# A change to a kernel

A Trainium2 kernel in raw Bass. Each change is traced through the code before it is run; then its result is given, and at the end why.

## The inputs

From the reference program:

~~~python
D_MODEL = 1024
BATCH = 1
SEQ = 1024
DEPTH = 1
DEC_BATCH = 8
DEC_SEQ = 4
PAST_LEN = 4096
PAGE_SIZE = 128
LRU_WIDTH = 768
LRU_BLOCKS = 12
LRU_BLOCK = LRU_WIDTH // LRU_BLOCKS
CONV_W = 4
RG_C = 8.0
SSM_WIDTH = 512
SSM_GROUP = 16
SSM_GROUPS = SSM_WIDTH // SSM_GROUP
SSM_STATE = 64
ATTN_HEADS = 12
HEAD_DIM = 64
ATTN_WIDTH = ATTN_HEADS * HEAD_DIM
DILATED_GROUPS = ((128, 1), (512, 4), (2048, 16))
W_MAX = max(w for w, _ in DILATED_GROUPS)
Q_BLOCK = 128
N_BRANCH = 3
D_FF = 4 * D_MODEL
IN_COLS = LRU_WIDTH + SSM_WIDTH + 3 * ATTN_WIDTH + N_BRANCH * D_MODEL
SPLITS = (LRU_WIDTH, LRU_WIDTH + SSM_WIDTH, LRU_WIDTH + SSM_WIDTH + ATTN_WIDTH,
          LRU_WIDTH + SSM_WIDTH + 2 * ATTN_WIDTH, LRU_WIDTH + SSM_WIDTH + 3 * ATTN_WIDTH)
RMS_EPS = 1e-6
NEG_INF = -1e30
kernel_name = 'hybrid_rglru_s5_dilated_attn_decode_step'
~~~

The reference program's inputs, by name, type and shape:

~~~text
x_prompt: float32 [1, 1024, 1024]
x_sample: float32 [8, 4, 1024]
state_conv: float32 [1, 8, 3, 768]
state_lru: float32 [1, 8, 768]
state_ssm_re: float32 [1, 8, 32, 64]
state_ssm_im: float32 [1, 8, 32, 64]
cache_k: float32 [1, 8, 2048, 12, 64]
cache_v: float32 [1, 8, 2048, 12, 64]
norm_pre_mix: float32 [1, 1024]
norm_post_mix: float32 [1, 1024]
norm_pre_mlp: float32 [1, 1024]
norm_post_mlp: float32 [1, 1024]
w_in: float32 [1, 1024, 6656]
conv_w: float32 [1, 4, 768]
conv_b: float32 [1, 768]
lru_wr: float32 [1, 12, 64, 64]
lru_br: float32 [1, 12, 64]
lru_wi: float32 [1, 12, 64, 64]
lru_bi: float32 [1, 12, 64]
lru_lambda: float32 [1, 768]
ssm_lambda_re: float32 [1, 32, 64]
ssm_lambda_im: float32 [1, 32, 64]
ssm_log_dt: float32 [1, 32]
ssm_b_re: float32 [1, 32, 64, 16]
ssm_b_im: float32 [1, 32, 64, 16]
ssm_c_re: float32 [1, 32, 16, 64]
ssm_c_im: float32 [1, 32, 16, 64]
ssm_d: float32 [1, 32, 16]
glu_w: float32 [1, 512, 1024]
glu_b: float32 [1, 1024]
w_proj_a: float32 [1, 768, 1024]
w_proj_b: float32 [1, 512, 1024]
w_proj_c: float32 [1, 768, 1024]
w_out: float32 [1, 1024, 1024]
mlp_w1: float32 [1, 1024, 4096]
mlp_w2: float32 [1, 4096, 1024]
~~~

## The kernel

This version passes the check below. Parts that the changes do not touch are left out, as marked.

~~~python
from contextlib import ExitStack
import numpy as np
import concourse.bass as bass
from concourse import mybir
F32 = mybir.dt.float32
F32R = mybir.dt.float32r
ALU = mybir.AluOpType
ACT = mybir.ActivationFunctionType
P = 128
D = 1024
KD = D // P
T = 1024
NB, TS = 8, 4
NS = NB * TS
N = T + NS
NBLK, BLK = 3, (T + NS) // 3
LRU, S5W, AW, DFF = 768, 512, 768, 4096
HEADS, HD = 12, 64
HP = HEADS // 2
CW = 4
G, GC, NST = 32, 16, 64
J = G // 2
L = 8
C = T // L
EPS = 1e-6
W_MAX = 2048
GROUPS = ((128, 1), (512, 4), (2048, 16))
NEAR = 512
# ... lines 29 to 40 left out
FCH = 4
NCH = DFF // P // FCH
# ... lines 43 to 53 left out
UPS = list(range(2, NCH))
SUPER = [1, 2, 3, 0]
T_NAMES = ["11", "t1", "t2", "22", "t3", "21", "t4"]
UP_ORDER = [("11", "11"), ("s1", "t1"), ("s2", "t2"), ("s3", "t3"), ("s4", "22"), ("12", "21"), ("22", "t4")]
DOWN_ORDER = [("11", "11"), ("s2", "t2"), ("s3", "t3"), ("22", "t4"), ("s1", "t1"), ("s4", "22"), ("12", "21")]
NP = len(T_NAMES)
E_DOWN = NP * len(UPS)
E_ALL = E_DOWN + 2 * NP * len(SUPER)
# ... lines 62 to 68 stand in the diff
OUT_BANKS = 6
OWN_HIGH = KD + 4
# ... lines 71 to 87 left out
QUADS, ROUNDS = NB // 4, HP * NB // 4
# ... lines 89 to 130 left out
    first = 0
# ... lines 132 to 135 left out
    return max(m for m, w, q, first in members(g) if first <= j)
# ... lines 137 to 140 left out
def wait(eng, sem, value):
    if isinstance(value, int) and value <= 0:
        return
    eng.wait_ge(sem, value)
class Steps:
    def __init__(self, eng, sem):
        self.eng, self.sem, self.n, self.base = eng, sem, 0, 0
# ... lines 148 to 168 left out
        self.sem, self.left = sem, left
def past(eng, r, n):
    if n > 0:
        eng.wait_ge(r.sem, r.left + n)
def hybrid_layer(nc, t):
    v, s, pe = nc.vector, nc.scalar, nc.tensor
    with ExitStack() as ctx:
# ... lines 176 to 181 left out
        w_raw = own("w_raw", [P, 2, KD * P])
# ... lines 183 to 185 left out
        stage = own("stage", [P, 2, N])
        ident = own("ident", [P, P])
        ones = own("ones", [P, P])
# ... lines 189 to 193 left out
        ROW = 4 * N
# ... lines 195 to 199 left out
        def at(area, off, name, shape, dt=F32):
# ... lines 201 to 225 left out
        QB, KH = 4096, FCH * HALF * 4
# ... lines 227 to 233 left out
        def quad(area, off, name):
            return at(area, off, name, [P, KD * P])[:]
        q_b = [{"11": w_raw[:, 0], "22": w_raw[:, 1], "12": quad("B", 0, "q12"), "21": quad("B", QB, "q21"),
# ... lines 237 to 243 left out
        spare = (at("B", 8 * ROW, "spare_hi", [P, KD, P], F32R)[:], at("B", 8 * ROW + QB, "spare_lo", [P, KD, P], F32R)[:])
        def slot(e):
            return spare if e == SPARE else slots[e % 3]
        def sum_of(name):
# ... lines 248 to 255 stand in the diff
        o_t["t1"] = o_t["12"]
        sums = [at("A", n * KH, f"sum{n}", [P, FCH, HALF]) for n in range(4)] + [at("R", n * KH, f"sum{n + 4}", [P, FCH, HALF]) for n in range(3)]
        quadrant = {(0, 0): sums[6], (0, 1): sums[5], (1, 0): sums[3], (1, 1): sums[2]}
        down_op = [operand_pair("A", 8 * ROW + 4 * n * ROW, f"do{n}") for n in range(2)]
        t_raw = [at("B", 4 * ROW + n * KH, f"t_raw{n}", [P, FCH, HALF]) for n in range(2)]
        RES_AT = [4 * ROW + k * ROW for k in range(4)] + [12 * ROW + 2 * QB + k * ROW for k in range(2)] + [QB + k * ROW for k in range(2)]
        res_rows = [at("B", off, f"res_y{k}", [P, N]) for k, off in enumerate(RES_AT)]
        j_t = {"11": stage[:, 0], "22": stage[:, 1]}
        for n, name in enumerate(("12", "21")):
            j_t[name] = at("B", 12 * ROW + 2 * QB + n * ROW, "j_" + name, [P, N])[:]
# ... lines 266 to 278 stand in the diff
        def own_row(q, k):
# ... lines 280 to 286 stand in the diff
                self.sum = at(area, AREA // 2 + 2 * ROW, name + "_sum", [P, N])
                self.rs = at(area, AREA // 2 + 3 * ROW, name + "_rs", [P, N])
                self.rstd = at(area, AREA // 2 + 4 * ROW, name + "_rstd", [P, N])
# ... lines 290 to 319 left out
        pre_rstd = own("pre_rstd", [P, N])
# ... lines 321 to 327 left out
        for n in range(2):
            off = 97312 + n * 1344
# ... lines 330 to 335 left out
        bias = at("BR", 14336, "bias", [P, T])
# ... lines 337 to 354 left out
        ps = ctx.enter_context(nc.psum_tensor("ps", [P, 8, 512], F32))
        def banks(x):
            return ps[:, 4 * x:4 * x + 4, 0:QUART]
# ... lines 358 to 364 stand in the diff
            return ps[:, 3 * b:3 * b + 3, 0:BLK]
        w_loaded = sems("w_loaded", 2)
# ... lines 367 to 374 left out
        class NormSems:
            def __init__(self, name, tiles):
                self.t = tiles
                self.sq = sem(name + "_sq")
                self.added = sem(name + "_added")
                self.sum = sem(name + "_sum")
                self.rs = sem(name + "_rs")
                self.h = sem(name + "_h")
                if name in ("n_in", "n_pre"):
                    self.hi = sem(name + "_hi")
                    self.lo = sem(name + "_lo")
        n_in = NormSems("n_in", t_in)
        n_mix, n_pre, n_ff = (NormSems(x, t_late) for x in ("n_mix", "n_pre", "n_ff"))
# ... lines 388 to 398 left out
        lam_e, lam_a = sem("lam_e"), sem("lam_a")
# ... lines 400 to 406 left out
        sa_zero, sa_q, sa_vt, sa_vn, sa_s, sa_masked, sa_nb, sa_p, sa_t, sa_pt, sa_pv, sa_norm, sa_ot, sa_o = (
            sem("sa_" + x) for x in ("zero", "q", "vt", "vn", "s", "masked", "nb", "p", "t", "pt", "pv", "norm", "ot", "o"))
# ... lines 409 to 418 left out
        x2_done, x2_in, y_done, y_out = (sem(x) for x in ("x2_done", "x2_in", "y_done", "y_out"))
        go = sem("go")
        last_mm, last_kept, last_rows, y_own = sem("last_mm"), sem("last_kept"), sem("last_rows"), sem("y_own")
# ... lines 422 to 430 left out
        t_out = [Resumed(toep_in[1], 16 * L * (S5_N // 2)), Resumed(const_in, 80)]
        w_sum, w_high, w_low = Resumed(sa_zero, 1), Resumed(sa_q, 1), Resumed(sa_vt, 1)
        w_low_two = Resumed(sa_norm, ROUNDS)
        entry, kept_act, kept_dve = Resumed(sa_vn, 1), Resumed(us_zero, 1), Resumed(lam_e, 1)
        t_made, x_made = Resumed(lam_a, 1), Resumed(d5p, 1)
        squared, y22_made = Resumed(sa_pt, ROUNDS), Resumed(sa_ot, ROUNDS)
        x_high, x_low = Resumed(d5, 2), Resumed(a5, 4)
# ... lines 438 to 443 stand in the diff
            return (x[0:P * G * C].rearrange("(x g n) -> x g n", x=P, g=G),
                    x[P * G * C:].rearrange("(r n) -> r n", n=NS))
# ... lines 446 to 453 left out
        def _(sy):
            def weights(i):
                for b in range(2):
                    wait(sy, w_split[b], i)
                    src = t["w"].rearrange("(i b) p k -> i b p k", b=2)
                    src = src[i, b] if isinstance(i, int) else src[bass.ds(i, 1), b].rearrange("a p k -> p (a k)")
                    sy.dma_start(w_raw[:, b], src).then_inc(w_loaded[b], 16)
# ... lines 461 to 492 left out
            def toep_load(c):
# ... lines 494 to 496 left out
                for tau in range(L):
                    off = (L - 1 - tau) * GC
# ... lines 499 to 684 left out
            def plain_store(n):
                sy.wait_ge(hid_f, n + 1)
                c, low, k = n // FCH, n % FCH < 2, n // FCH * N + n % 2 * HALF
                for half in range(2):
                    to = hp_d[c][:, n % 2 * HALF:(n % 2 + 1) * HALF] if low and half else h_d[T_NAMES.index(
                        "11" if low else "2" + str(half + 1))][:, k:k + HALF]
                    sy.dma_start(to, stage[:, 1, half * HALF:(half + 1) * HALF]).then_inc(h_out.sem, 16)
            def up_quad(g, name):
                first = up_tile(UPS[g]) + (2 if name[0] == "2" else 0)
                c = (int(name[1]) - 1) * FCH * P
                to = up_source(g, name)
                sem = quad_in[g % 2 if name == "22" else 0][name]
                sy.dma_start(to.rearrange("p (t k) -> p t k", t=2),
# ... lines 698 to 704 stand in the diff
                                 ).then_inc(quad_in[u][name].sem, 16)
            def t_store(g, name):
                c = UPS[g]
                if name[0] == "t":
                    past(sy, t_made, 4 * g + ("t3", "t1", "t2", "t4").index(name) + 1)
                else:
                    past(sy, squared, 4 * g + ("22", "12", "11", "21").index(name) + 1)
                src = o_11[g % 2] if name == "11" else o_t[name]
                sy.dma_start(h_d[NP * (c // 2) + T_NAMES.index(name)][:, c % 2 * N:(c % 2 + 1) * N], src
                             ).then_inc(t_out[name in MADE_B].sem, 16)
# ... lines 715 to 726 left out
            def t_load(j):
                n = NP * SUPER[j // NP] + T_NAMES.index(DOWN_ORDER[j % NP][1])
                past(sy, t_low, j - 1)
                sy.dma_start(t_raw[j % 2][:].rearrange("p k n -> p (k n)"), h_d[n]).then_inc(t_raw_in[j % 2].sem, 16)
# ... lines 731 to 738 left out
            for g in range(len(UPS)):
# ... lines 740 to 751 left out
                past(sy, w_low, NP * g + 6)
                next_quad(g + 1, "12")
# ... lines 754 to 768 stand in the diff
                past(sy, h_out, 32 * STD)
                if c:
                    past(sy, t_out[1], 16 * (4 * JOB + 4 * c))
                else:
                    stored_t(JOB)
# ... lines 774 to 786 stand in the diff
                    if j + 2 < NP * len(SUPER):
                        if (j + 2) % NP == 0:
                            m = (j + 2) // NP
                            if m + 1 < len(SUPER):
                                stored_t(2 * (m + 1))
# ... lines 792 to 798 stand in the diff
                            if i == 2:
                                past(sy, w_sum, w0 + 5 + u)
                                down_quad(n + 1, u, "11")
# ... lines 802 to 804 left out
                            if i == 5:
                                past(sy, w_low_two, l0 + 2 * 3 + u + 1 - E_DOWN)
                                down_quad(n + 1, u, "22")
# ... lines 808 to 817 stand in the diff
                    if own_row(q, k):
                        sy.wait_ge(y_own, OWN_ROWS.index(k) + 1)
                    else:
                        sy.wait_ge(y_done, rows_added(q, k + 1))
                    sy.dma_start(t["y"][:, k, last_piece(q)], res_rows[k][:, last_piece(q)]).then_inc(y_out, 16)
            sy.wait_ge(y_out, 16 * KD * LAST_P)
        @block.gpsimd
        def _(pool):
            pool.memset(zeros[:], 0.0).then_inc(w_zero, 1)
            pool.wait_ge(w_zero, 1)
            def low_of(i, b):
                pool.wait_ge(w_half, 2 * i + b + 1)
                pool.tensor_tensor(w_lo[:, b].rearrange("p k m -> p (k m)"), w_raw[:, b],
                                   w_hi[:, b].rearrange("p k m -> p (k m)").bitcast(F32), ALU.subtract).then_inc(w_split[b], 1)
            def split(i, b, used, skip=0, to=None):
                pool.wait_ge(*used)
                pool.wait_ge(w_loaded[b], 16 * (i + 1))
                hi, lo = (w.rearrange("p k m -> p (k m)") for w in (to or (w_hi[:, b], w_lo[:, b])))
                pool.tensor_tensor(hi.rearrange("p (a m) -> p a m", a=2), w_raw[:, b].rearrange("p (a m) -> p a m", a=2), zeros[:].unsqueeze(1).broadcast_to([P, 2, KD * P // 2]), ALU.add).then_inc(w_half, 1)
                pool.wait_ge(w_half, 2 * i + (b + 1 - skip))
                pool.tensor_tensor(lo, w_raw[:, b], hi.bitcast(F32), ALU.subtract).then_inc(w_split[b], 1)
# ... lines 839 to 868 left out
            for n in range(4):
                hi, lo = first_w[n]
# ... lines 871 to 876 left out
            def low(e, src):
                hi, lo = (w.rearrange("p k m -> p (k m)") for w in slot(e))
                past(pool, w_high, e + 1)
                pool.tensor_tensor(lo, src, hi.bitcast(F32), ALU.subtract).then_inc(w_low.sem, 1)
            def total(to, a, b, op):
                pool.tensor_tensor(to, a, b, op).then_inc(w_sum.sem, 1)
# ... lines 883 to 905 left out
            def quads_in(eng, n, u, name):
# ... lines 907 to 909 left out
                elif name == "22":
                    seen = 16 * (len(UPS) // 2)
                past(eng, quad_in[u][name], seen + 32 * (n + 1))
# ... lines 913 to 925 stand in the diff
                        past(pool, entry, E_DOWN)
                    total(q["s2"], q["s1"], q["11"], ALU.subtract)
# ... lines 928 to 934 stand in the diff
                    total(q_b[u]["s2"], q_b[u]["12"], q_b[u]["s2"], ALU.subtract)
            pool.wait_ge(x2_in, 16 * KD)
            for q in range(LAST_P):
                for k in range(KD):
                    if not own_row(q, k):
# ... lines 940 to 942 left out
                        pool.tensor_tensor(y, y, ff_tmp[n % 4], ALU.add).then_inc(y_done, 1)
        @block.scalar
        def _(act):
            step = Steps(act, act_own)
            def squares(n, src, ready):
                for k in range(KD):
                    ready(k)
                    wait(act, n.added, k - 1)
                    s.activation(n.t.sq[:, k % 2], src[:, k], ACT.Square).then_inc(n.sq, 1)
            def root(n):
                act.wait_ge(n.sum, 1)
                s.activation(blocks(n.t.rs[:]), pset(0), ACT.Sqrt, bias=EPS, scale=1.0 / D).then_inc(n.rs, 1)
# ... lines 955 to 1200 left out
            def unit(n, src):
                act.wait_ge(hid_z, n + 1)
                past(act, h_out, 32 * n)
                s.activation(stage[:, 1], src, ACT.Square).then_inc(hid_f, 1)
            def x_high_part(name, src):
                n = X_OPS.index(name)
                past(act, x_made, {"11": 1, "22": 2, "21": 4, "t3": 5, "t1": 6, "t2": 7, "t4": 8}[name])
                s.activation(up_op[name][0][:].rearrange("p k n -> p (k n)"), xq[src][:].rearrange("p k n -> p (k n)"),
                             ACT.Copy).then_inc(x_high.sem, 1)
            def entry_high(e):
                if e == SPARE:
                    past(act, w_low_two, E_ALL - 2 * NP + 2 * 2 + 2 - E_DOWN)
                elif e >= 3:
                    past(act, entry, e - 2)
                if e < E_DOWN:
                    g, name = e // NP, UP_ORDER[e % NP][0]
                    src = up_source(g, name)
                    if name[0] == "s":
                        past(act, w_sum, 4 * g + {"s1": 1, "s2": 2, "s3": 3, "s4": 4}[name])
                    else:
                        past(act, quad_in[g % 2 if name == "22" else 0][name], 16 * ((g // 2 if name == "22" else g) + 1))
# ... lines 1222 to 1228 stand in the diff
                        seen = 16 * (len(UPS) // 2 if name == "22" else (0 if u else len(UPS)))
                        past(act, quad_in[u][name], seen + 32 * (n + 1))
                s.activation(slot(e)[0].rearrange("p k m -> p (k m)"), src, ACT.Copy).then_inc(w_high.sem, 1)
            def t_high_part(j):
                past(act, t_raw_in[j % 2], 16 * (j // 2 + 1))
                past(act, entry, E_DOWN + 2 * (j - 1) if j >= 2 else E_DOWN - NP + 2 + j)
                s.activation(down_op[j % 2][0][:].rearrange("p k n -> p (k n)"), t_raw[j % 2][:].rearrange("p k n -> p (k n)"),
                             ACT.Copy).then_inc(t_high.sem, 1)
            def keep(g, name, x):
# ... lines 1238 to 1242 left out
                s.activation(four(o_11[g % 2] if name == "11" else o_t[name]), banks(x), ACT.Copy).then_inc(kept_act.sem, 1)
            def square(g, name):
# ... lines 1245 to 1250 left out
                s.activation(x, x, ACT.Square).then_inc(squared.sem, 1)
# ... lines 1252 to 1281 left out
            for e in range(E_ALL):
                past(act, entry, e + 1 if e < E_ALL - 2 * 2 else 0)
                if e < E_DOWN:
# ... lines 1285 to 1322 stand in the diff
            step = Steps(dve, dve_own)
            def tt(out, a, b, op):
# ... lines 1325 to 1327 left out
            def add_square(n, k):
                dve.wait_ge(n.sq, k + 1)
                wait(dve, n.added, k)
                if k == 0:
                    v.tensor_copy(n.t.sum[:], n.t.sq[:, 0]).then_inc(n.added, 1)
                else:
                    v.tensor_tensor(n.t.sum[:], n.t.sum[:], n.t.sq[:, k % 2], ALU.add).then_inc(n.added, 1)
# ... lines 1335 to 1337 left out
            def inverse_root(n):
                dve.wait_ge(n.rs, 1)
                step(v.reciprocal(n.t.rstd[:], n.t.rs[:]))
            def normed_parts(n, src, gain):
                for k in range(KD + 1):
                    if k < KD:
                        wait(dve, n.lo, k - 1)
# ... lines 1345 to 1791 left out
            def scaled(tile, b, uses):
                dve.wait_ge(mm_ready[b], uses + 1)
                wait(dve, hid_f, tile)
                got = pset(b) if tile < FCH else ps[:, 4 * b:4 * b + 3, 0:BLK]
# ... lines 1796 to 1815 left out
            def x_low_part(name, src):
                past(dve, x_high, X_OPS.index(name) + 1)
                hi, lo = up_op[name]
# ... lines 1819 to 1842 left out
            def t_low_part(j):
                past(dve, t_high, j + 1)
                hi, lo = down_op[j % 2]
                v.tensor_tensor(flat(lo), flat(t_raw[j % 2]), flat(hi).bitcast(F32), ALU.subtract).then_inc(t_low.sem, 1)
            def ps_add(e, g, to, other):
                past(dve, entry, e + 1)
                past(dve, kept_act, 2 * g + 2)
                v.tensor_tensor(four(to), four(other), banks(e % 2), ALU.add).then_inc(kept_dve.sem, 1)
                past(dve, kept_dve, 5 * g + e % NP - 1)
            def t_part(n, to, a, b, op):
                v.tensor_tensor(to, a, b, op).then_inc(t_made.sem, 1)
                past(dve, t_made, n)
            past(dve, x_low, NP)
            def low(e):
# ... lines 1857 to 1863 stand in the diff
                past(dve, t_out[1], 16 * 4 * g)
                ps_add(e + 2, g, o12, o11)
                ps_add(e + 3, g, o21, o12)
# ... lines 1867 to 1949 stand in the diff
                v.reciprocal(rstd_ps, ff_rs).then_inc(n_ff.h, 1)
                dve.wait_ge(n_ff.h, q + 1)
# ... lines 1952 to 1959 stand in the diff
                    dve.wait_ge(y_own, OWN_ROWS.index(k) + 1)
                else:
# ... lines 1962 to 1987 stand in the diff
        @block.tensor
        def _(te):
            def product(i, b, kts, dst, w0, hi, lo, ready, uses, tick=None):
# ... lines 1991 to 2002 left out
            def nothing(k):
                pass
# ... lines 2005 to 2237 left out
            def out_tile(q, pos):
# ... lines 2239 to 2245 left out
                hi, lo = out_w[n]
# ... lines 2247 to 2296 left out
            for b in range(2):
                te.wait_ge(w_split[b], P_MLP + 2)
                te.wait_ge(mm_free[b], USES[P_MLP] + 1)
                hi, lo = up_w[b]
# ... lines 2301 to 2308 left out
            for n in range(FCH, STD):
# ... lines 2310 to 2314 left out
                for k in range(KD):
                    for part, (w, y) in enumerate(((w_hi, mop_hi), (w_hi, mop_lo), (w_lo, mop_hi))):
                        for q in range(NBLK):
                            mm = pe.matmul(ps[:, 4 * b + q, 0:BLK], w[:, b, k], y[:, k, piece(q)],
                                           start=(k == 0 and part == 0), stop=(k == KD - 1 and part == 2))
# ... lines 2320 to 2335 stand in the diff
                                       y[:, k, q % 2 * QUART:(q % 2 + 1) * QUART],
                                       start=(k == 0 and part == 0), stop=(k == FCH - 1 and part == 2))
                mm.then_inc(last_mm, 1)
# ... lines 2339 to 2347 left out
            for g in range(len(UPS)):
                for i, (_, name) in enumerate(UP_ORDER):
# ... lines 2350 to 2359 left out
                    strassen(e, up_op[name], e % 2).then_inc(entry.sem, 1)
            for n in range(len(SUPER)):
                for i in range(NP):
                    j = NP * n + i
                    past(te, t_low, j + 1)
                    if n == len(SUPER) - 1 and i >= NP - 2:
                        for z in range(2):
                            q = 2 * (i - NP + 2) + z
                            for u in range(2):
                                past(te, w_low_two, 2 * j + u + 1)
                                for m in range(2):
# ... lines 2371 to 2383 stand in the diff
def _tiles(w):
    k, m = w.shape
# ... lines 2386 to 2391 left out
def kernel(**inputs):
# ... lines 2393 to 2426 left out
    rows = np.concatenate([np.arange(W_MAX - NEAR, W_MAX),
# ... lines 2428 to 2437 left out
    arrays = dict(
# ... lines 2439 to 2453 left out
        bias=_log_count(T - P + np.arange(P)[:, None] - np.arange(T)[None, :]),
# ... lines 2455 to 2469 left out
    got = run_bass_kernel_spmd(nc, [feed], core_ids=[0]).results[0]
    y, keep, ya, p_ssm, s_ssm = (np.asarray(got["out_" + k]) for k in outs)
    y = y.transpose(2, 1, 0).reshape(N, D)
    def kept(row, tiles, cols):
        return np.moveaxis(keep[row:row + tiles, :, cols], 2, 0).reshape(-1, tiles * P)
# ... lines 2475 to 2489 left out
~~~

## The check

Each version is built for the chip and then run in the instruction-level simulator with its race detector on. The run must end, and the outputs must be finite and agree with the reference within bounds. A version can fail by a data race, a semaphore race, a deadlock, NaN or inf, wrong values, a read of memory that it has not written, or a refusal by the build. The simulator fills memory that was never written with NaN and refuses most reads of bytes that still belong to an earlier tile. The race detector takes semaphore waits and drains, with what follows from them, as order. Queue order serves between TensorE's matmuls and transposes, except in the row-tile case below; on another engine it does not order a compute instruction's write after an earlier compute instruction's read, whatever the distance. It also counts as data races, when nothing orders them, two engines on one PSUM bank and 32-partition quadrant, reads included; two matmuls from different row tiles of one tiling mode into one bank and quadrant; and two Pool instructions in which different Q7 cores both read or both write the same 16 partitions, the cores being counted from each operand's start partition. A wait on an engine's compute instruction covers its earlier compute instructions. Most reads of SBUF or PSUM bytes last written under another tensor's name are refused, padding included.

## Change 1, to the kernel above

~~~diff
--- before.py
+++ after.py
@@ -62,7 +62,7 @@
 SPARE = E_ALL - 1
 HALF, QUART = N // 2, N // 4
 LAST_P, LAST_B = 4, N // 4
-LAST_BANKS = 5
+LAST_BANKS = 4
 LAST_COLS = [(1, 0), (1, 1), (0, 0), (0, 1)]
 OWN_ROWS = [1, 4, 6]
 OUT_ORDER = [list(range(KD))] * 2 + [[2, 3, 0, 1, 4, 5, 6, 7]]
@@ -248,8 +248,13 @@
             return {"s3": "21", "s4": "s1"}.get(name, name)
         def up_source(g, name):
             return q22_odd if name == "22" and g % 2 else q_b[0][sum_of(name)]
-        def down_source(u, name):
-            return q_b[u][{"s3": "21", "s4": "s2"}.get(name, name)]
+        r_first = dict(q_b[1])
+        for name, off in (("11", 4 * ROW), ("21", 4 * ROW + QB), ("22", 6 * ROW)):
+            r_first[name] = quad("A", off, "r_first" + name)
+        def quads(n, u):
+            return r_first if (n, u) == (0, 1) else q_b[u]
+        def down_source(n, u, name):
+            return quads(n, u)[{"s3": "21", "s4": "s2"}.get(name, name)]
         o_t = {"22": stage[:, 1]}
         for n, name in enumerate(("12", "21", "t2", "t3", "t4")):
             o_t[name] = at("R", n * ROW, "o_" + name, [P, N])[:]
@@ -266,13 +271,17 @@
         MADE_A, MADE_B = ("22", "t3", "11"), ("t1", "21", "t2", "t4")
         h_d = nc.dram_tensor("tmp_h", (NP * len(SUPER), P, FCH * HALF), F32, kind="Internal").ap()
         hp_d = nc.dram_tensor("tmp_hp", (2, P, N), F32, kind="Internal").ap()
-        ff_sq = [stage[:, 0, n * LAST_B:(n + 1) * LAST_B] for n in range(4)]
         ff_rs = stage[:, 1, 0:LAST_B]
         def last_piece(q):
             h, z = LAST_COLS[q]
             return slice(h * HALF + z * QUART, h * HALF + (z + 1) * QUART)
-        LAST_ROWS = [1, 3, 5, 7, 0, 2, 4, 6]
-        LAST_KEPT = 5 * len(UPS) + 2 * NP * len(SUPER) - 4
+        RES_WHEN = {1: (4, 5), NP - 2: (0, 1), NP - 1: (2, 3, 6, 7)}
+        JOB_SLOT = [4, 11]
+        K0 = 5 * len(UPS)
+        LAST_KEPT = K0 + 2 * (2 * NP + 4)
+        odd_sq = stage[:, 0].rearrange("p (k n) -> p k n", k=4)
+        even_sq = [stage[:, 1, LAST_B:3 * LAST_B].rearrange("p (k n) -> p k n", k=2),
+                   w_raw[:].rearrange("p a k -> p (a k)")[:, 4 * LAST_B:6 * LAST_B].rearrange("p (k n) -> p k n", k=2)]
         def last_acc(q, k):
             h, z = LAST_COLS[q]
             return quadrant[k % 2, h][:, k // 2, z * QUART:(z + 1) * QUART]
@@ -280,7 +289,23 @@
             return q == LAST_P - 1 and k in OWN_ROWS
         def rows_added(q, k):
             return KD * q + k - sum(own_row(q, n) for n in range(k))
-        ff_tmp = [w_raw[:, n // 2, n % 2 * LAST_B:(n % 2 + 1) * LAST_B] for n in range(4)]
+        ff_tmp = [w_raw[:].rearrange("p a k -> p (a k)")[:, n * LAST_B:(n + 1) * LAST_B] for n in range(4)]
+        def odd_rows(q):
+            h, z = LAST_COLS[q]
+            return quadrant[1, h][:, :, z * QUART:(z + 1) * QUART]
+        def even_rows(q, first, last):
+            h, z = LAST_COLS[q]
+            return quadrant[0, h][:, first:last, z * QUART:(z + 1) * QUART]
+        def sums_done(q, n):
+            return 2 * q + 1 + n // 2 if q < LAST_P - 1 else 2 * q + max(n, 1)
+        def odd_squared(q):
+            return 3 * q - 1 if q else 1
+        def even_squared(q, n):
+            return 3 * q + 3 + n // 2 if q < LAST_P - 1 else 3 * q + 1 + max(n, 1)
+        def odd_summed(q):
+            return 3 * q + 1 if q else 2
+        def even_summed(q):
+            return 3 * q + 5
         class NormTiles:
             def __init__(self, area, name):
                 self.sq = at(area, AREA // 2, name + "_sq", [P, 2, N])
@@ -358,7 +383,8 @@
         def four(ap):
             return ap.rearrange("p (b n) -> p b n", b=4)
         o_11 = [stage[:, 0], pre_rstd[:]]
-        sum_ps, total_ps, rstd_ps, own_ps = (ps[:, n, 0:LAST_B] for n in (5, 6, 7, 0))
+        rstd_ps, own_ps = (ps[:, n, 0:LAST_B] for n in (7, 4))
+        total_ps = [ps[:, n, 0:LAST_B] for n in (5, 6)]
         def blocks(ap):
             return ap.rearrange("p (b n) -> p b n", b=NBLK)
         def pset(b):
@@ -438,6 +464,21 @@
         t_high, t_low = Resumed(sa_nb, ROUNDS), Resumed(sa_p, ROUNDS)
         rows_dead, combined = Resumed(sa_masked, ROUNDS), Resumed(sa_t, ROUNDS)
         JOB = len(UPS)
+        def in_pieces(x, u):
+            return x[:, 2 * u:2 * u + 2].rearrange("p m (z n) -> p m z n", z=2)
+        def down_banks(u):
+            return banks(u).rearrange("p (m z) n -> p m z n", m=2)
+        def kept(eng, j, u):
+            if j < 0:
+                past(eng, kept_dve, K0 - 1 + u)
+            elif j < NP:
+                past(eng, kept_act, 2 * len(UPS) + 2 * j + u + 1)
+            elif j < 3 * NP:
+                past(eng, kept_dve, K0 + 2 * (j - NP) + u + 1)
+            elif j == 3 * NP:
+                past(eng, kept_act, 2 * len(UPS) + 2 * NP + u + 1)
+            else:
+                past(eng, kept_dve, K0 + 2 * (j - NP - 1) + u + 1)
         X_OPS = ["11", "22", "t1", "t2", "t3", "21", "t4"]
         def scratch_rows(x):
             x = x.rearrange("r n -> (r n)")
@@ -698,7 +739,7 @@
                              t["w"][first:first + 2, :, c:c + FCH * P].rearrange("t p k -> p t k")).then_inc(sem.sem, 16)
             def down_quad(n, u, name):
                 c = (int(name[0]) - 1) * FCH * P + (int(name[1]) - 1) * 2 * P
-                to = q_b[u][name].rearrange("p (t c k) -> p t c k", t=2, c=2)
+                to = quads(n, u)[name].rearrange("p (t c k) -> p t c k", t=2, c=2)
                 for a in range(2):
                     first = down_tile(2 * SUPER[n] + a) + 2 * u
                     sy.dma_start(to[:, :, a], t["w"][first:first + 2, :, c:c + 2 * P].rearrange("t p k -> p t k")
@@ -754,15 +795,13 @@
                 if g == JOB - 1:
                     past(sy, entry, E_DOWN - 3)
                     stored_t(2)
-                    for j in range(2):
-                        t_load(j)
-                for name in MADE_A[0:2 if g == JOB - 1 else 3]:
+                    t_load(0)
+                    past(sy, entry, E_DOWN - 2)
+                    for name in ("11", "21", "22"):
+                        down_quad(0, 1, name)
+                    t_load(1)
+                for name in MADE_A:
                     t_store(g, name)
-            past(sy, entry, E_DOWN - 1)
-            for name in ("11", "21", "22"):
-                down_quad(0, 1, name)
-            for name in ("11",) + MADE_B:
-                t_store(JOB - 1, name)
             past(sy, entry, E_DOWN)
             down_quad(0, 1, "12")
             def job_load(c):
@@ -774,13 +813,10 @@
                 for name in ("22", "12", "11", "21"):
                     src = hp_d[c] if name == "12" else h_d[T_NAMES.index(name)][:, c * N:(c + 1) * N]
                     sy.dma_start(j_t[name], src).then_inc(j_in.sem, 16)
-            def job_store(c):
-                for n, (name, at) in enumerate((("t3", "22"), ("t1", "12"), ("t2", "11"), ("t4", "21"))):
-                    past(sy, t_made, 4 * (JOB + c) + n + 1)
-                    sy.dma_start(h_d[T_NAMES.index(name)][:, c * N:(c + 1) * N], j_t[at]).then_inc(t_out[1].sem, 16)
-            def nothing():
-                pass
-            JOBS = {NP: lambda: job_load(0), NP + 4: lambda: job_store(0), NP + 6: lambda: job_load(1), 2 * NP + 3: lambda: job_store(1)}
+            def job_store(c, n):
+                name, at = (("t3", "22"), ("t1", "12"), ("t2", "11"), ("t4", "21"))[n]
+                past(sy, t_made, 4 * (JOB + c) + n + 1)
+                sy.dma_start(h_d[T_NAMES.index(name)][:, c * N:(c + 1) * N], j_t[at]).then_inc(t_out[1].sem, 16)
             for n in range(len(SUPER)):
                 for i in range(NP):
                     j = NP * n + i
@@ -792,7 +828,14 @@
                             else:
                                 past(sy, t_out[1], 16 * (4 * JOB + 8))
                         t_load(j + 2)
-                    JOBS.get(j, nothing)()
+                    if j == 0:
+                        for name in MADE_B:
+                            t_store(JOB - 1, name)
+                    for c in range(2):
+                        if j == JOB_SLOT[c] - 2:
+                            job_load(c)
+                        if 2 <= j - JOB_SLOT[c] < 6:
+                            job_store(c, j - JOB_SLOT[c] - 2)
                     if n + 1 < len(SUPER):
                         w0, l0 = 4 * len(UPS) + 8 * n, E_DOWN + 2 * NP * n
                         for u in range(2):
@@ -808,10 +851,13 @@
                             if i == 6:
                                 past(sy, w_low_two, l0 + 2 * 6 + u + 1 - E_DOWN)
                                 down_quad(n + 1, u, "12")
-                    elif i == NP - 1:
-                        past(sy, t_low, NP * len(SUPER))
-                        past(sy, w_low_two, E_ALL - 3 - E_DOWN)
-                        for k in range(KD):
+                    elif i in RES_WHEN:
+                        if i == NP - 2:
+                            past(sy, t_low, NP * len(SUPER) - 1)
+                        if i == NP - 1:
+                            past(sy, t_low, NP * len(SUPER))
+                            past(sy, w_low_two, E_ALL - 3 - E_DOWN)
+                        for k in RES_WHEN[i]:
                             sy.dma_start(res_rows[k][:], t["x2_d"][:, k]).then_inc(x2_in, 16)
             for q in range(LAST_P):
                 for k in range(KD):
@@ -913,13 +959,15 @@
             for n in range(len(SUPER)):
                 e, c = E_DOWN + 2 * NP * n, 4 * len(UPS) + 8 * n
                 for u in range(2):
-                    q = q_b[u]
+                    q = quads(n, u)
                     for name in ("21", "22", "11"):
                         quads_in(pool, n, u, name)
                     if n:
                         past(pool, w_low_two, e - 2 + u - E_DOWN)
                     else:
                         past(pool, w_low, E_DOWN)
+                    if n == 0 and u == 1:
+                        past(pool, entry, E_DOWN - 1)
                     total(q["s1"], q["21"], q["22"], ALU.add)
                     past(pool, w_sum, c + 2 * u + 1)
                     if n == 0 and u == 1:
@@ -928,7 +976,7 @@
                 past(pool, w_sum, c + 4)
                 for u in range(2):
                     past(pool, w_low_two, e + u + 1 - E_DOWN)
-                    total(q_b[u]["21"], q_b[u]["11"], q_b[u]["21"], ALU.subtract)
+                    total(quads(n, u)["21"], quads(n, u)["11"], quads(n, u)["21"], ALU.subtract)
                 for u in range(2):
                     quads_in(pool, n, u, "12")
                     past(pool, w_low_two, e + 2 + u + 1 - E_DOWN)
@@ -1222,7 +1270,7 @@
                 else:
                     n, i, u = (e - E_DOWN) // (2 * NP), (e - E_DOWN) // 2 % NP, e % 2
                     name = DOWN_ORDER[i][0]
-                    src = down_source(u, name)
+                    src = down_source(n, u, name)
                     if name[0] == "s":
                         past(act, w_sum, 4 * len(UPS) + 8 * n + {"s1": 1 + 2 * u, "s2": 2 + 2 * u, "s3": 5 + u, "s4": 7 + u}[name])
                     else:
@@ -1285,38 +1333,58 @@
                     g, i = e // NP, e % NP
                     if i < 2:
                         keep(g, ("11", "22")[i], e % 2)
-                ahead = E_DOWN - 3 <= e < E_DOWN
-                if e + 3 < E_ALL and not ahead:
+                if e >= E_DOWN:
+                    j, u = (e - E_DOWN) // 2, e % 2
+                    if j < NP or j == 3 * NP:
+                        if (j, u) == (2, 0):
+                            past(act, w_low_two, 6)
+                        if (j, u) == (3, 0):
+                            past(act, w_low_two, 8)
+                        if (j, u) == (4, 0):
+                            past(act, t_out[0], 16 * 3 * JOB)
+                            past(act, t_out[1], 16 * 4 * JOB)
+                        if (j, u) == (3 * NP, 0):
+                            past(act, combined, 2)
+                        s.activation(in_pieces(sums[j % NP], u), down_banks(u), ACT.Copy).then_inc(kept_act.sem, 1)
+                if e + 3 < E_ALL:
                     entry_high(e + 3)
                 if e == 0:
                     x_high_part("21", "21")
                     x_high_part("t4", "12")
+                if e in (E_DOWN - 3, E_DOWN - 2):
+                    t_high_part(e - E_DOWN + 3)
                 if e < E_DOWN:
                     for name in ((), (), (), (), ("22",), ("12",), ("11", "21"))[i]:
                         square(g, name)
-                if ahead:
-                    entry_high(e + 3)
-                if e in (E_DOWN - 3, E_DOWN - 2):
-                    t_high_part(e - E_DOWN + 3)
                 if e >= E_DOWN and e % 2 and (e - E_DOWN) // 2 + 2 < NP * len(SUPER):
                     t_high_part((e - E_DOWN) // 2 + 2)
-            def last_square(q, x):
-                n = LAST_ROWS[x]
+            def odd_square(q):
                 past(act, kept_dve, LAST_KEPT)
-                if n % 2 == 0:
-                    act.wait_ge(last_kept, 4 * q + n // 2 + 1)
-                wait(act, n_ff.added, KD * q + x - 3)
-                s.activation(ff_sq[x % 4], last_acc(q, n), ACT.Square).then_inc(n_ff.sq, 1)
+                if q:
+                    act.wait_ge(n_ff.added, odd_summed(q - 1))
+                s.activation(odd_sq, odd_rows(q), ACT.Square).then_inc(n_ff.sq, 1)
+            def even_square(q, first, last):
+                act.wait_ge(last_kept, sums_done(q, last - 1))
+                s.activation(even_sq[first // 2][:, first % 2:first % 2 + last - first], even_rows(q, first, last),
+                             ACT.Square).then_inc(n_ff.sq, 1)
             def last_root(q):
                 act.wait_ge(n_ff.sum, q + 1)
                 wait(act, n_ff.h, q)
-                s.activation(ff_rs, total_ps, ACT.Sqrt, bias=EPS, scale=1.0 / D).then_inc(n_ff.rs, 1)
+                s.activation(ff_rs, total_ps[q % 2], ACT.Sqrt, bias=EPS, scale=1.0 / D).then_inc(n_ff.rs, 1)
             past(act, t_out[1], 16 * (4 * JOB + 8))
+            past(act, w_low_two, E_ALL - 2 - E_DOWN)
+            odd_square(0)
             for q in range(LAST_P):
-                for x in range(KD):
-                    last_square(q, x)
-                    if q and x == 5:
-                        last_root(q - 1)
+                if q < LAST_P - 1:
+                    odd_square(q + 1)
+                if q:
+                    last_root(q - 1)
+                even_square(q, 0, 2)
+                if q < LAST_P - 1:
+                    even_square(q, 2, 4)
+                else:
+                    even_square(q, 2, 3)
+                    even_square(q, 3, 4)
             last_root(LAST_P - 1)
         @block.vector
         def _(dve):
@@ -1857,7 +1925,7 @@
                 n, i, u = (e - E_DOWN) // (2 * NP), (e - E_DOWN) // 2 % NP, e % 2
                 hi, lo = (w.rearrange("p k m -> p (k m)") for w in slot(e))
                 past(dve, w_high, e + 1)
-                v.tensor_tensor(lo, down_source(u, DOWN_ORDER[i][0]), hi.bitcast(F32), ALU.subtract).then_inc(w_low_two.sem, 1)
+                v.tensor_tensor(lo, down_source(n, u, DOWN_ORDER[i][0]), hi.bitcast(F32), ALU.subtract).then_inc(w_low_two.sem, 1)
             for g in range(len(UPS)):
                 e, m, o11 = NP * g, 4 * g, o_11[g % 2]
                 o12, o21, o22 = (o_t[x] for x in ("12", "21", "22"))
@@ -1867,83 +1935,89 @@
                 tt(o12, o12, o22, ALU.add)
                 v.tensor_tensor(o22, o22, o21, ALU.add).then_inc(y22_made.sem, 1)
                 ps_add(e + 4, g, o12, o12)
+                if g == JOB - 1:
+                    low(E_DOWN)
+                    t_low_part(0)
                 ps_add(e + 5, g, o11, o11)
+                if g == JOB - 1:
+                    low(E_DOWN + 1)
+                    ps_add(e + 6, g, o21, o21)
+                    t_low_part(1)
                 past(dve, squared, m + 2)
                 past(dve, t_out[0], 16 * 3 * g)
                 t_part(m + 1, o_t["t3"], o22, o12, ALU.subtract)
                 if g == JOB - 1:
-                    low(E_DOWN)
-                ps_add(e + 6, g, o21, o21)
-                if g == JOB - 1:
-                    t_low_part(0)
-                    low(E_DOWN + 1)
+                    low(E_DOWN + 2)
+                else:
+                    ps_add(e + 6, g, o21, o21)
                 past(dve, squared, m + 3)
                 t_part(m + 2, o12, o12, o11, ALU.subtract)
                 t_part(m + 3, o_t["t2"], o_t["t3"], o11, ALU.add)
-                if g == JOB - 1:
-                    t_low_part(1)
-                    low(E_DOWN + 2)
                 past(dve, squared, m + 4)
                 t_part(m + 4, o_t["t4"], o21, o_t["t2"], ALU.subtract)
-            def job(c):
+            def job_part(c, i):
                 past(dve, j_in, 16 * 4 * (c + 1))
-                n = 4 * (JOB + c)
-                t_part(n + 1, j_t["22"], j_t["22"], j_t["12"], ALU.subtract)
-                t_part(n + 2, j_t["12"], j_t["12"], j_t["11"], ALU.subtract)
-                t_part(n + 3, j_t["11"], j_t["22"], j_t["11"], ALU.add)
-                t_part(n + 4, j_t["21"], j_t["21"], j_t["11"], ALU.subtract)
-            def in_pieces(x, u):
-                return x[:, 2 * u:2 * u + 2].rearrange("p m (z n) -> p m z n", z=2)
-            def combine(to, a):
+                n = 4 * (JOB + c) + i + 1
+                if i == 0:
+                    t_part(n, j_t["22"], j_t["22"], j_t["12"], ALU.subtract)
+                elif i == 1:
+                    t_part(n, j_t["12"], j_t["12"], j_t["11"], ALU.subtract)
+                elif i == 2:
+                    t_part(n, j_t["11"], j_t["22"], j_t["11"], ALU.add)
+                else:
+                    t_part(n, j_t["21"], j_t["21"], j_t["11"], ALU.subtract)
+            def down_add(j, u):
+                past(dve, entry, E_DOWN + 2 * j + u + 1)
+                n, i = j // NP, j % NP
+                into = (((1, 0),), ((4, 1),), ((3, 3),), ((2, 2), (5, 5)))[i - 1] if n == 3 else ((i, i),)
+                if n == 3:
+                    kept(dve, j - 1, u)
+                    past(dve, combined, COMBINED[j])
+                else:
+                    kept(dve, j - NP, u)
+                for to, other in into:
+                    mm = v.tensor_tensor(in_pieces(sums[to], u), in_pieces(sums[other], u), down_banks(u), ALU.add)
+                mm.then_inc(kept_dve.sem, 1)
+            def combine(n, to, a):
+                past(dve, combined, n)
                 v.tensor_tensor(flat(sums[to]), flat(sums[to]), flat(sums[a]), ALU.add).then_inc(combined.sem, 1)
-            K0 = 5 * len(UPS)
-            ALL_TO = [(6, 5, 3, 2), (5, 3, 2), (3, 2), (3,), (5, 2), (5,), (6,)]
-            COMBINE = [(), ((1, 0),), ((2, 1),), ((3, 2),), ((1, 4), (2, 4)), ((5, 1),), ((6, 0),)]
-            for n in range(len(SUPER)):
-                last = n == len(SUPER) - 1
-                for i in range(NP - 2 if last else NP):
-                    j = NP * n + i
-                    if n == 0 and i == 4:
-                        past(dve, t_out[0], 16 * 3 * JOB)
-                        past(dve, t_out[1], 16 * 4 * JOB)
-                    for u in range(2):
-                        past(dve, entry, E_DOWN + 2 * j + u + 1)
-                        got = banks(u).rearrange("p (m z) n -> p m z n", m=2)
-                        if n == 0:
-                            v.tensor_copy(in_pieces(sums[i], u), got).then_inc(kept_dve.sem, 1)
-                        else:
-                            past(dve, kept_dve, K0 + 2 * (j - (1 if last else NP)) + u + 1)
-                            for x in ALL_TO[i] if last else (i,):
-                                to = in_pieces(sums[x], u)
-                                mm = v.tensor_tensor(to, to, got, ALU.add)
-                            mm.then_inc(kept_dve.sem, 1)
-                        if E_DOWN + 2 * j + u + 3 < E_ALL:
-                            low(E_DOWN + 2 * j + u + 3)
-                    if last and i == NP - 3:
-                        low(E_ALL - 1)
-                    if j + 2 < NP * len(SUPER):
-                        t_low_part(j + 2)
-                    if j in (NP + 2, 2 * NP + 1):
-                        job(j // NP - 1)
-                    if n == len(SUPER) - 2:
-                        past(dve, kept_dve, K0 + 2 * j + 2)
-                        for to, a in COMBINE[i]:
-                            combine(to, a)
-                            past(dve, combined, sum(len(x) for x in COMBINE[:i]) + 1 + COMBINE[i].index((to, a)))
-            def last_sum(q, n):
-                i, x = NP - 2 + q // 2, 4 * q + n
-                dve.wait_ge(last_mm, x + 1)
+            def next_low(e):
+                if e < E_ALL:
+                    low(e)
+            COMBINE = {2 * NP + 1: (6, 0), 2 * NP + 2: (1, 0), 2 * NP + 3: (2, 1), 2 * NP + 4: (3, 2), 2 * NP + 5: (1, 4), 2 * NP + 6: (2, 4),
+                       3 * NP: (5, 1), 3 * NP + 1: (6, 0), 3 * NP + 2: (5, 1), 3 * NP + 3: (3, 4), 3 * NP + 4: (2, 4)}
+            COMBINED = {3 * NP + 1: 7, 3 * NP + 2: 8, 3 * NP + 3: 9, 3 * NP + 4: 10}
+            for j in range(3 * NP + 5):
+                for u in range(2):
+                    by_act = j < NP or j == 3 * NP
+                    if not by_act:
+                        down_add(j, u)
+                    next_low(E_DOWN + 2 * j + u + 3)
+                    if u == 0:
+                        for c in range(2):
+                            if 0 <= j - JOB_SLOT[c] < 4:
+                                job_part(c, j - JOB_SLOT[c])
+                        if j in COMBINE:
+                            kept(dve, j - 1, 0)
+                            kept(dve, j - 1, 1)
+                            combine(list(COMBINE).index(j), *COMBINE[j])
+                if j == 3 * NP + 4:
+                    next_low(E_ALL - 1)
+                t_low_part(j + 2) if j + 2 < NP * len(SUPER) else None
+            def last_sum(q, first, last):
+                dve.wait_ge(last_mm, 4 * q + last)
                 past(dve, kept_dve, LAST_KEPT)
-                to = sums[i][:, n, q % 2 * QUART:(q % 2 + 1) * QUART]
-                v.tensor_tensor(to, to, ps[:, x % LAST_BANKS, 0:LAST_B], ALU.add).then_inc(last_kept, 1)
-            def add_last(q, x):
-                n = KD * q + x
-                dve.wait_ge(n_ff.sq, n + 1)
-                wait(dve, n_ff.added, n)
-                if x == 0:
-                    v.tensor_copy(sum_ps, ff_sq[x % 4]).then_inc(n_ff.added, 1)
-                else:
-                    v.tensor_tensor(sum_ps if x < KD - 1 else pre_rstd[:, last_piece(q)], sum_ps, ff_sq[x % 4], ALU.add).then_inc(n_ff.added, 1)
+                past(dve, combined, len(COMBINE))
+                to = even_rows(q, first, last)
+                v.tensor_tensor(to, to, ps[:, first:last, 0:LAST_B], ALU.add).then_inc(last_kept, 1)
+            def odd_sum(q):
+                dve.wait_ge(n_ff.sq, odd_squared(q))
+                v.tensor_tensor(odd_sq[:, 0:2], odd_sq[:, 0:2], odd_sq[:, 2:4], ALU.add).then_inc(n_ff.added, 1)
+                dve.wait_ge(n_ff.added, odd_summed(q) - 1)
+                v.tensor_tensor(pre_rstd[:, last_piece(q)], odd_sq[:, 0], odd_sq[:, 1], ALU.add).then_inc(n_ff.added, 1)
+            def even_sum(q):
+                dve.wait_ge(n_ff.sq, even_squared(q, 3))
+                v.tensor_tensor(even_sq[0], even_sq[0], even_sq[1], ALU.add).then_inc(n_ff.added, 1)
             def last_inverse(q):
                 dve.wait_ge(n_ff.rs, q + 1)
                 wait(dve, last_rows, KD * q)
@@ -1952,8 +2026,9 @@
             def last_row(q, k):
                 n = rows_added(q, k)
                 src = last_acc(q, k)
-                dve.wait_ge(last_kept, 4 * q + 4)
+                dve.wait_ge(last_kept, sums_done(q, 3))
                 if own_row(q, k):
+                    dve.wait_ge(x2_in, 16 * KD)
                     to, y = own_ps, res_rows[k][:, last_piece(q)]
                     step(v.scalar_tensor_tensor(out=to, in0=src, scalar=gains[:, 3, k:k + 1], in1=rstd_ps, op0=ALU.mult, op1=ALU.mult))
                     v.tensor_tensor(y, y, to, ALU.add).then_inc(y_own, 1)
@@ -1962,26 +2037,26 @@
                     wait(dve, y_done, n - 3)
                     v.scalar_tensor_tensor(out=ff_tmp[n % 4], in0=src, scalar=gains[:, 3, k:k + 1],
                                            in1=rstd_ps, op0=ALU.mult, op1=ALU.mult).then_inc(last_rows, 1)
-            past(dve, w_low_two, E_ALL - 2 - E_DOWN)
-            dve.wait_ge(x2_in, 16 * KD)
+            past(dve, w_low_two, E_ALL - E_DOWN)
+            odd_sum(0)
             for q in range(LAST_P):
-                for x in range(4):
-                    add_last(q, x)
-                rows = list(range(KD)) if q else []
-                for n in range(2):
-                    last_sum(q, n)
-                for x in (4, 5):
-                    add_last(q, x)
+                last_sum(q, 0, 2)
+                if q < LAST_P - 1:
+                    odd_sum(q + 1)
+                if q > 1:
+                    for k in range(3, KD):
+                        last_row(q - 2, k)
+                last_sum(q, 2, 4 if q < LAST_P - 1 else 3)
                 if q:
                     last_inverse(q - 1)
-                for k in rows[0:3]:
-                    last_row(q - 1, k)
-                for n in range(2, 4):
-                    last_sum(q, n)
-                for x in (6, 7):
-                    add_last(q, x)
-                for k in rows[3:]:
-                    last_row(q - 1, k)
+                if q < LAST_P - 1:
+                    even_sum(q)
+                if q:
+                    for k in range(3):
+                        last_row(q - 1, k)
+            last_sum(LAST_P - 1, 3, 4)
+            for k in range(3, KD):
+                last_row(LAST_P - 2, k)
             last_inverse(LAST_P - 1)
             for k in range(KD):
                 last_row(LAST_P - 1, k)
@@ -2320,16 +2395,29 @@
                     if n == STD - 1 and k == FCH - 1:
                         mm.then_inc(rows_dead.sem, 1)
                 mm.then_inc(mm_ready[b], 1)
+            def total_part(q, src, first=False, last=False):
+                return pe.matmul(total_ps[q % 2], ones[:], src, start=first, stop=last)
             def last_total(q):
-                te.wait_ge(n_ff.added, KD * (q + 1))
-                wait(te, n_ff.rs, q)
-                pe.matmul(total_ps, ones[:], pre_rstd[:, last_piece(q)], start=True, stop=True).then_inc(n_ff.sum, 1)
+                te.wait_ge(n_ff.added, even_summed(q))
+                wait(te, n_ff.rs, q - 1)
+                total_part(q, pre_rstd[:, last_piece(q)], first=True)
+                total_part(q, even_sq[0][:, 0])
+                total_part(q, even_sq[0][:, 1], last=True).then_inc(n_ff.sum, 1)
+            def end_total():
+                q = LAST_P - 1
+                te.wait_ge(n_ff.sq, even_squared(q, 1))
+                total_part(q, even_sq[0][:, 0])
+                total_part(q, even_sq[0][:, 1])
+                te.wait_ge(n_ff.sq, even_squared(q, 2))
+                total_part(q, even_sq[1][:, 0])
+                te.wait_ge(n_ff.sq, even_squared(q, 3))
+                total_part(q, even_sq[1][:, 1], last=True).then_inc(n_ff.sum, 1)
             def last_tile(e, op, q, n):
                 (w_h, w_l), x = slot(e), 4 * q + n
-                if x < LAST_BANKS:
-                    past(te, kept_dve, LAST_KEPT - 1 + x // 4)
+                if q == 0:
+                    past(te, kept_dve, LAST_KEPT - 1)
                 else:
-                    te.wait_ge(last_kept, x - LAST_BANKS + 1)
+                    te.wait_ge(last_kept, sums_done(q - 1, n))
                 for k in range(FCH):
                     for part, (w, y) in enumerate(((w_h, op[0]), (w_h, op[1]), (w_l, op[0]))):
                         mm = pe.matmul(ps[:, x % LAST_BANKS, 0:LAST_B], w[:, FCH * (n % 2) + k],
@@ -2371,13 +2459,17 @@
                                     last_tile(E_DOWN + 2 * j + u, down_op[j % 2], q, 2 * u + m)
                                     if q and (u, m) == (1, 0):
                                         last_total(q - 1)
+                                        if q == LAST_P - 1:
+                                            te.wait_ge(n_ff.added, odd_summed(q))
+                                            wait(te, n_ff.rs, q - 1)
+                                            total_part(q, pre_rstd[:, last_piece(q)], first=True)
                     else:
                         for u in range(2):
                             e = E_DOWN + 2 * j + u
                             past(te, w_low_two, 2 * j + u + 1)
-                            past(te, kept_dve, 5 * len(UPS) + 2 * (j - 1) + u + 1)
+                            kept(te, j - 1, u)
                             strassen(e, down_op[j % 2], u).then_inc(entry.sem, 1)
-            last_total(LAST_P - 1)
+            end_total()
 def _features(a):
     n = a.shape[-1] // P
     return a.reshape(-1, n, P).transpose(2, 1, 0)
~~~

### Trace

1. Hunks in order.
 - Constants: `LAST_BANKS` 5→4.
 - `r_first` puts three u=1 quadrants of n=0 in area A, over `sums[2]` and `sums[3]`. `odd_sq`, `even_sq` and `ff_tmp` lie in `stage` and `w_raw`. Count helpers are new.
 - PSUM: `total_ps` banks 5 and 6, `rstd_ps` 7, `own_ps` 4.
 - `kept()` maps (j,u) to `kept_act` or `kept_dve`.
 - Sync: `down_quad` moves to entry 40; job loads, job stores and `res_rows` loads are spread out.
 - Pool: `quads(n, u)` and a wait on entry 41.
 - Scalar: copies banks to `sums` for j<7 and j=21; squares become batched.
 - Vector: g=5 order, `job_part`, `down_add`, `COMBINE`/`COMBINED`, and a new tail.
 - Tensor: totals of three to five matmuls; `kept(te, j - 1, u)`.

2. Constants. NP=7, `len(UPS)`=6, E_DOWN=42, E_ALL=98, K0=30. `down_add` runs for j=7..20 and 22..25, 18 values and 36 increments, so `kept_dve` ends at 66. `LAST_KEPT = K0 + 2 * (2 * NP + 4)` is 66. The counts agree.

3. `r_first` under `sums`. "11" and "21" fill A 4·ROW..4·ROW+8192 (`sums[2]`); "22" starts at 6·ROW (`sums[3]`). Could the j=2 copy destroy "21" while it is needed? Its last use is s3 at e=47, whose low part makes `w_low_two` 6; `past(act, w_low_two, 6)` closes it. "22" is last used at e=49, count 8, awaited at (3,0). Does that wait hang? DVE issues low(49) at j=2,u=0 and needs `entry_high(49)`, issued by the scalar engine at e=46, before e=48. No hang. Which up operand held A 4·ROW..8·ROW is left out; entry 40 covers names 11, t1, t2, t3 and 22 only.

4. g=5 reorder. `ps_add(e + 6, g, o21, o21)` now precedes `past(dve, squared, m + 2)`. Is its write of o21 ordered after the read in `tensor_tensor(o22, o22, o21, ...)`? `ps_add(e + 4)` comes after that read and ends in a wait on its own `kept_dve`, which covers it. Liveness: at e=39 the scalar engine runs `entry_high(42)` and `t_high_part(0)`, fed by `t_load(0)` after entry 39. At e=40, `entry_high(43)` needs `r_first["11"]`, requested after entry 40. Neither load awaits the squares. This place runs.

5. Jobs. Load 0 goes at sync j=2, DVE parts at j=4..7, stores at j=6..9. At j=9 the last store of job 0 is issued, then `job_load(1)` awaits `t_out[1]` 16·28. Job 1 stores at 13..16, and j=19 awaits 16·32 before `res_rows` 4 and 5 overwrite `j_t` at j=22. Rows 0 and 1 go at j=26 after `t_low` 27, which frees `t_raw[0]`. Ordered.

6. Tail counts. `n_ff.added`: odd_sum(0) 2, odd_sum(1) 4, even_sum(0) 5, then 7, 8, 10, 11; `odd_summed` gives 2, 4, 7, 10 and `even_summed` 5, 8, 11. `n_ff.sq` runs 1; 2,3,4; 5,6,7; 8,9,10; 11,12,13, as the helpers say. `last_kept` runs 1..9 and `sums_done(3, n)` gives 7, 7, 8, 9. `even_sq[0]` is rewritten only after `last_root(q-1)` saw `n_ff.sum`, hence after the matmuls. Bank n is reused only after `sums_done(q - 1, n)`. These hold.

7. Algebra of the combine. For n≤2: 6+=0, 1+=0, 2+=1, 3+=2, 1+=4, 2+=4, 5+=1, the old sums. For n=3, `sums[0]` is M0, `sums[1]` M0+M1, `sums[4]` M0+M1+M2. These go to 6, 5, 3 and 2, M3 goes to 3, and M4 to 2 and 5. The intended values match.

8. Ordering of each combine against `down_add` of the same j. The loop issues `down_add(j, 0)`, `next_low`, the combine, then `down_add(j, 1)`. At j=15..20 the target pairs are (1;6,0), (2;1,0), (3;2,1), (4;3,2), (5;1,4), (6;2,4): disjoint. At j=22, sums 1 is written from 0 beside 6+=0; at 23, 4 from 1 beside 5+=1: no conflict.

9. j=24. `down_add(24, 0)` uses `((3, 3),)`: it reads and writes `sums[3][:, 0:2]`, raising `kept_dve` to 63. The combine is (3,4), index 9. Its waits are `kept(dve, j - 1, 0)` and `kept(dve, j - 1, 1)`, so 30+2·15+2 = 62, and `past(dve, combined, 9)`. It then reads and writes all of `sums[3]`. Does anything between supply 63? `next_low(93)` awaits `w_high` 94; `entry_high(93)` is issued at e=90 after entry 91 and a Pool sum, none of which awaits `kept_dve` 63. So the combine overwrites bytes that `down_add(24, 0)` read and wrote, with no wait on it.

10. Other side of j=24. `down_add(24, 1)` awaits entry 92, `kept(dve, 23, 1)` = 62 and `COMBINED[24]` = 9, that is, combines 0..8. Combine 9 makes the count 10, which is not awaited. Entry 92 comes from strassen e=91, which awaits `w_low_two` 50 (low(91), issued at j=23,u=0) and `kept_dve` 62; neither follows combine 9. The read and write of `sums[3][:, 2:4]` are thus also unordered with it. The Trainium skill's VectorE page, on the DRAIN, says it does not make a same-engine read-after-write safe, so queue order cannot close this.

11. j=25 repeats it: `((2, 2), (5, 5))` against combine (2,4) on `sums[2]`. The combine awaits up to j=24's 64 while `down_add(25, 0)` makes 65; `down_add(25, 1)` awaits `combined` 10, not 11.

12. Weighing. Steps 9 to 11 give unordered accesses to the same SBUF on the vector engine, present on every schedule because no semaphore path exists. Nothing printed suggests a deadlock or refusal before them. Values might come out right through queue order, but the detector should report a data race at j=24 on `sums[3]`. The remaining doubt is the left-out layout of area A.

Verdict before the run: it fails with a data race (chance of passing: 6 in 100).

### Result

The version failed with a data race.

~~~text
RaceCondition: Single-core race (core 0)
READ(sum3_116) without proper synchronization with prior op WRITE(sum3_116) which is DVE instruction #1349, but this READ is only synchronized with DVE instructions through #1346.
Prior Instruction I-7154 : DVE TensorTensor wait:S[sa_t]>=21 out=[dt.float32@sum3_116_set:[[2112, 128], [1, 1056]]] in=[dt.float32@sum3_116_set:[[2112, 128], [1, 1056]], dt.float32@ps_set:[[4096, 128], [512, 4], [1, 264]]] op=AluOpType.add  update:S[lam_e]++1
Current Instruction I-7160 : DVE TensorTensor wait:S[sa_t]>=21 out=[dt.float32@sum3_116_set:[[2112, 128], [1, 2112]]] in=[dt.float32@sum3_116_set:[[2112, 128], [1, 2112]], dt.float32@sum4_117_set:[[2112, 128], [1, 2112]]] op=AluOpType.add  update:S[sa_t]++1
~~~

## Trying a fix

Step 9 found this fault, and step 11 its twin on `sums[2]`: in the message, I-7154 is `down_add(24, 0)`, I-7160 is combine (3,4), and `sum3_116` is `sums[3]`. The two `COMBINE` targets at j=24 and j=25 need exchanging, which mends both places.

~~~diff
--- before.py
+++ after.py
@@ -1986,5 +1986,5 @@
                     low(e)
             COMBINE = {2 * NP + 1: (6, 0), 2 * NP + 2: (1, 0), 2 * NP + 3: (2, 1), 2 * NP + 4: (3, 2), 2 * NP + 5: (1, 4), 2 * NP + 6: (2, 4),
-                       3 * NP: (5, 1), 3 * NP + 1: (6, 0), 3 * NP + 2: (5, 1), 3 * NP + 3: (3, 4), 3 * NP + 4: (2, 4)}
+                       3 * NP: (5, 1), 3 * NP + 1: (6, 0), 3 * NP + 2: (5, 1), 3 * NP + 3: (2, 4), 3 * NP + 4: (3, 4)}
             COMBINED = {3 * NP + 1: 7, 3 * NP + 2: 8, 3 * NP + 3: 9, 3 * NP + 4: 10}
             for j in range(3 * NP + 5):
~~~

At j=24 the combine touches `sums[2]` and `sums[4]`, beside a `down_add` on `sums[3]`. At j=25 it touches `sums[3]` after `kept` has awaited both halves of j=24, and `down_add(25, u)` awaits `combined` 10, which covers (2,4). Both sums keep their terms and the count stays 11. `odd_square` awaits `kept_dve` 66, raised after the last combine. The rewritten tail, never reached so far, and the left-out layout are the remaining risk. Chance of passing: 77 in 100.

The patched version passed the check.

The pass confirms that the exchange removes the reported pair and its twin at j=25, and in the simulator also bears out the tail; the patched version was not run on a chip. It cures the fault: the overlapping accesses now lie in different trips, joined by waits already in the code. No wait is added and no part of the change is given up; additions into `sums[3]` and `sums[2]` only change their order.

## Why change 1 failed

The deciding rule, from the stated check, is that of two vector instructions on the same bytes, at least one of which writes them, the later needs a wait or a drain that covers the earlier; queue order did not serve here. Before the change the combines stood after both halves of a trip, behind `past(dve, kept_dve, K0 + 2 * j + 2)`, and each was followed by a wait on `combined`, so no add shared a trip with an unordered combine.

Chip harm is unclear. The Trainium skill's VectorE page denies that DRAIN makes a same-engine read-after-write safe, but it also reports that one intervening DVE op removes the staleness, and `next_low(93)` stands between the first pair. `down_add(24, 1)` directly follows the combine, but starts reading at column 1056, far from the writer's measured stale tail.

The trace in hindsight. Step 9 decided it, and steps 10 and 11 named the reverse side and the repeat; all three hold. Step 3 left the former owner of area A's 4·ROW to 8·ROW open, as those lines are left out; the pass, which keeps `r_first`, settles that for the checker only. It likewise bears out the counts of steps 4 to 6 and the sums of step 7 in the simulator.

To carry over. When accumulation is interleaved with whole-tile combines on the vector engine, list for each trip what each half-tile add touches. Then check that the trip's combine either shares with the adds only bytes that all of them merely read, or is ordered by waits or drains against each half's add, whether it stands between the two or after both; the previous trip's counts alone do not order them.
